# A change to a kernel

A Trainium2 kernel in raw Bass. Each change is traced through the code before it is run; then its result is given, and at the end why.

## The inputs

From the reference program:

~~~python
D_MODEL = 1024
BATCH = 1
SEQ = 512
DEPTH = 2
HEAD_DIM = 64
D_MIX = D_MODEL
N_META = 16
BLOCK = 128
PAD = BLOCK - N_META
ROPE_THETA = 500000.0
ROPE_DIM = HEAD_DIM // 4
NEG = -1e30
DSA_HEADS = 4
IDX_HEADS = 4
IDX_DIM = 64
TOPK_MAX = 256
FOX_HEADS = 4
GLA_HEADS = 4
GLA_DK = 64
GLA_DV = 128
GLA_RANK = 16
GLA_TAU = 16.0
GLA_CHUNK = 64
D_FF = ((8 * D_MODEL + 3 * 256 - 1) // (3 * 256)) * 256
IN_SPLITS = (
    DSA_HEADS * HEAD_DIM, HEAD_DIM, HEAD_DIM,
    IDX_HEADS * IDX_DIM, IDX_HEADS, IDX_DIM,
    FOX_HEADS * HEAD_DIM, FOX_HEADS * HEAD_DIM, FOX_HEADS * HEAD_DIM, FOX_HEADS,
    GLA_HEADS * GLA_DK, GLA_HEADS * GLA_DK, GLA_HEADS * GLA_DV, GLA_HEADS * GLA_DV, GLA_RANK,
)
N_IN = sum(IN_SPLITS)
kernel_name = 'hybrid_dsa_fox_gla_block'
_drawn_inputs = setup_inputs
def setup_inputs(seed: int = 0) -> dict:
    key = jax.random.key(seed)
    ks = jax.random.split(key, 16)
    f32 = jnp.float32
    def normal(k, shape, scale):
        return jax.random.normal(k, shape, f32) * scale
    def gain(k, shape):
        return 1.0 + 0.02 * jax.random.normal(k, shape, f32)
    return {
        'x': normal(ks[0], (BATCH, SEQ, D_MODEL), 1.0),
        'meta_tokens': normal(ks[1], (N_META, D_MODEL), 1.0),
        'attn_norm': gain(ks[2], (DEPTH, D_MODEL)),
        'w_in': normal(ks[3], (DEPTH, D_MODEL, N_IN), D_MODEL ** -0.5),
        'dsa_q_norm': gain(ks[4], (DEPTH, HEAD_DIM)),
        'dsa_k_norm': gain(ks[5], (DEPTH, HEAD_DIM)),
        'fox_q_norm': gain(ks[6], (DEPTH, HEAD_DIM)),
        'fox_k_norm': gain(ks[7], (DEPTH, HEAD_DIM)),
        'fox_f_bias': 2.0 + normal(ks[8], (DEPTH, FOX_HEADS), 0.1),
        'gla_gate_w2': normal(ks[9], (DEPTH, GLA_RANK, GLA_HEADS * GLA_DK), GLA_RANK ** -0.5),
        'gla_gate_b': normal(ks[10], (DEPTH, GLA_HEADS * GLA_DK), 0.1),
        'gla_out_norm': gain(ks[11], (DEPTH, GLA_DV)),
        'w_out': normal(ks[12], (DEPTH, D_MIX, D_MODEL), D_MIX ** -0.5),
        'ffn_norm': gain(ks[13], (DEPTH, D_MODEL)),
        'w_gate_up': normal(ks[14], (DEPTH, D_MODEL, 2 * D_FF), D_MODEL ** -0.5),
        'w_down': normal(ks[15], (DEPTH, D_FF, D_MODEL), D_FF ** -0.5),
    }
def setup_inputs(seed=0):
    import zlib
    import numpy as np
    out = dict(_drawn_inputs(seed))
    spreads = {}
    factors = {'dsa_q_norm': 8.0,
     'dsa_k_norm': 8.0,
     'fox_q_norm': 8.0,
     'fox_k_norm': 8.0,
     'gla_out_norm': 4.125}
    for name, (base, spread) in spreads.items():
        noise = np.random.default_rng([zlib.crc32(name.encode()), seed]).standard_normal(out[name].shape)
        drawn = base * np.exp(spread * noise) if base else spread * noise
        out[name] = jnp.asarray(drawn.astype(out[name].dtype))
    for name, factor in factors.items():
        out[name] = (out[name] * factor).astype(out[name].dtype)
    return out
~~~

## The kernel

This version passes the check below. Parts that the changes do not touch are left out, as marked.

~~~python
from contextlib import ExitStack
import numpy as np
import concourse.bass as bass
from concourse import mybir
F32 = mybir.dt.float32
F32R = mybir.dt.float32r
BF16 = mybir.dt.bfloat16
I32 = mybir.dt.int32
ALU = mybir.AluOpType
ACT = mybir.ActivationFunctionType
AX = mybir.AxisListType
DEPTH, D, SEQ, META = 2, 1024, 512, 16
NB = 5
BLK = -(-(META + SEQ) // NB)
N = -(-NB * BLK // 4) * 4
HALF = N // 2
# ... lines 17 to 28 left out
DKIK, IQ, SMALL, DQ, FQ, FK, FV, GQ, GK, GV, GG = 0, 1, 3, 4, 6, 8, 10, 12, 14, 16, 20
# ... lines 30 to 34 left out
ROW_DV, ROW_LR, ROW_FF, ROW_IW = 0, 64, 96, 100
# ... lines 36 to 38 left out
C_ID, C_ONE, C_BLK, C_ROT, C_COS, C_SIN = 0, 128, 256, 384, 512, 512 + N
C_CAU = C_SIN + N
C_TRI = C_CAU + QB
C_SEL = C_TRI + BLK
C_EPS = C_SEL + 4
C_EPS64 = C_EPS + 1
N_CST = C_EPS64 + 1
TOPK_ROUNDS = 1
STATS = 24
RING = 4
# ... lines 49 to 55 stand in the diff
    return slice(keys_to(i - 1) if i else 0, keys_to(i))
def rows_of(i):
    return slice(0, QB if i else META)
PE, ACTE, DVEE, POOLE, DMAE = "PE", "ACT", "DVE", "POOL", "DMA"
ENGINES = (PE, ACTE, DVEE, POOLE, DMAE)
# ... lines 61 to 74 left out
def act_us(columns, psum=False, pointer=False):
    return (0.17 if psum else 0.20) + columns / 1200 + (0.085 if pointer else 0)
def dve_us(columns, shared=False):
    return 0.16 + columns / 960 * (1.5 if shared else 1)
# ... lines 79 to 81 left out
NORM_ORDER = [DKIK, DQ, DQ + 1, FQ, FQ + 1, FK, FK + 1] + [GV + h for h in range(4)]
# ... lines 83 to 130 left out
PROJ_AT = [{s: n for n, s in enumerate(proj_halves(l))} for l in range(DEPTH)]
def work(l, step):
# ... lines 133 to 136 left out
    elif kind in ("logits", "turn", "values"):
        keys = keys_to(a[1])
    spreads = [(("spread", n), DMAE) for n in range(2)]
    def evicted(k):
        return (("proj", k, 1, PIECES - 1), DVEE)
    def turned(k):
        return (("turn_tile", k), ACTE)
    if kind == "proj":
        k, hf, p = a
# ... lines 146 to 149 left out
        if p == 0:
            if begins and k >= 2:
                first.append((("proj", k - 2, 1, PIECES - 1), ACTE))
            if q >= 3:
                first.append((("proj", *proj_halves(l)[q - 3], PIECES - 1), DVEE))
        if p == PIECES - 1 and begins and k >= 2:
            first.append((("proj", k - 2, 1, PIECES - 1), POOLE))
        out = [(PE, 8 * (0.0062 + 0.000439 * columns), first)]
        if p == PIECES - 1:
            out.append((DVEE, dve_us(columns), [(("prenorm", 0), ACTE)] + ([(("decays",), DVEE)] if k >= GG else [])))
            if hf == 1:
                out += [(ACTE, 1.06, [(step, PE)] + ([(("proj", k - 2, 1, PIECES - 1), DMAE)] if k >= 2 else [])),
                        (POOLE, 2.4, [(step, ACTE)]), (DMAE, 1.6, [(step, POOLE)])]
        return out
    if kind == "prenorm":
# ... lines 165 to 175 stand in the diff
        k = a[0]
        return [(DMAE, 1.3, [(("norm", k), DVEE) if k in NORMED else evicted(k)] + ([(("spread", 0), DMAE)] if k in ROPED[1] else []))]
    if kind == "rope":
        return [(PE, 0.9, [(("gather", k), DMAE) for k in ROPED[a[0]]]), (DVEE, 2 * dve_us(N, True) + dve_us(N), [])]
    if kind == "spread":
        return [(DMAE, 1.3 * len(ROPED[a[0]]), [(("rope", a[0]), DVEE)])]
    if kind == "split_k":
        return [(ACTE, 2 * act_us(NT), [(("spread", 0), DMAE)]), (DVEE, 2 * dve_us(NT, True), [])]
    if kind == "split_q":
        n = a[0]
        first = [(("spread", n // 4), DMAE)]
        if n in SPLIT_AFTER:
            first.append((("split_q", SPLIT_AFTER[n] - 1), DVEE))
# ... lines 189 to 223 left out
    if kind == "index":
        i, h = a
        n = 4 * (i - 1) + h
        cut = [keys] if keys <= 512 else [keys // 2] * 2
# ... lines 228 to 239 left out
    if kind == "logits":
        g, i, h = a
        u = HEADS[l].index(a)
        cut = [keys] if keys <= 512 else [keys // 2] * 2
        ready = ([(("part", FK + 1), ACTE), (("spread_sums",), POOLE), (("clear_even",), POOLE)] if g else
                 [(("split_k", 0), DVEE), (("split_q", 4 + h), DVEE)])
        before = []
# ... lines 247 to 326 left out
        for at in range(0, RING - width + 1):
# ... lines 328 to 333 left out
        before = {}
# ... lines 335 to 345 left out
    for chain in chains.values():
        before = {}
# ... lines 348 to 377 left out
BIAS = ({'gla_lo': -37.0, 'gla_att': 151.2, 'norm': 132.7, 'gla_out': 8.2, 'mixed': -31.8, 'gate': 1.2, 'index': 57.3, 'gla_mix': -328.9, 'choose': -44.8, 'proj': -42.0, 'scale': 32.6, 'gla_kv': 93.4, 'values': -31.0, 'turn_tile': 14.1, 'rope': 89.9, 'copies': 6.7, 'turn': 34.3, 'meta_turn': -6.1, 'fox': -43.2, 'back': -32.3, 'far_copies': -96.8, 'spread': 0.9, 'gather': 1.0, 'logits': -8.2, 'meta_values': 33.1, 'silu': -27.3, 'split_k': 0.2},
        {'prenorm': -41.2, 'gla_att': 98.7, 'gla_out': 368.1, 'mixed': -6.5, 'square': 103.6, 'gate': -19.3, 'out': -0.4, 'index': -12.3, 'gla_mix': -185.8, 'choose': -104.0, 'proj': -42.0, 'scale': 22.0, 'gla_kv': 44.1, 'values': -13.9, 'turn_tile': -12.7, 'clears': -77.3, 'copies': -62.0, 'turn': -7.7, 'meta_turn': 82.7, 'fox': -61.2, 'back': -28.1, 'logits': 19.8, 'meta_values': 22.3})
WINDOW = {PE: 0.15, ACTE: 0.1, DVEE: 0.1, POOLE: 0.0, DMAE: 0.0}
def plan(l, bias=None, start=9.0):
    bias = BIAS[l] if bias is None else bias
# ... lines 383 to 385 left out
    info, drains = {}, {("back",) + a: [(("spread_sums",), POOLE)] + [(("gate", t), PE) for t in range(2)] for a in ATTENDED[l]}
    for name, chain in chains.items():
# ... lines 388 to 395 left out
    at = {k: 0 for k in todo}
# ... lines 397 to 441 left out
        e, (t, _, name, key, place) = best
# ... lines 443 to 452 left out
        elif kind in AUX_KINDS and kind != "back" and e == EMPTIES.get(kind, ACTE):
# ... lines 454 to 462 left out
SQUARES = {k: n for n, k in enumerate(NORM_ORDER)}
NORMS = SQUARES
# ... lines 465 to 471 left out
PARTS = [(slice(0, CUT), slice(CUT, NT))] * (DEPTH - 1) + [(slice(META, META + SEQ),)]
class LayerSems:
# ... lines 474 to 479 stand in the diff
        self.job_done = [sem(f"job_done{b}_of{l}") for b in range(RING)]
        self.job_taken = [sem(f"job_taken{b}_of{l}") for b in range(RING)]
# ... lines 482 to 490 left out
        self.gate_ln = sem(f"gate_ln_of{l}")
        self.fox_ln = sem(f"fox_ln_of{l}")
# ... lines 493 to 521 left out
def hybrid_block(nc, hT, weights, params, consts, out):
    with ExitStack() as ctx:
        def sb(name, shape, dt=F32, scope=ctx):
            return scope.enter_context(nc.sbuf_tensor(name, shape, dt))
        def sem(name):
            return ctx.enter_context(nc.semaphore(name))
        h = sb("h", [128, KT, NT])
        xhi = sb("xhi", [128, KT, NT], F32R)
        xlo = sb("xlo", [128, KT, NT], F32R)
        raw = sb("raw", [128, 2, KT, 128])
        whi = sb("whi", [128, 2, KT, 128], F32R)
        wlo = sb("wlo", [128, 2, KT, 128], F32R)
# ... lines 534 to 541 stand in the diff
        xnb = sb("xnb", [128, 2, N])
        with ExitStack() as mixers:
            def mb(name, shape, dt=F32):
                return sb(name, shape, dt, mixers)
            with ExitStack() as split_output:
                mix_hi = sb("mix_hi", [128, KT, N], F32R, split_output)
                mix_lo = sb("mix_lo", [128, KT, N], F32R, split_output)
                q_keys = sb("q_keys", [128, N], F32R, split_output)
            feat = mb("feat", [128, N_PROJ, N])
            kk = mb("kk", [128, 4, N], F32R)
            q_split = mb("q_split", [128, 2, NT], F32R)
            k_fox = mb("k_fox", [128, 4, N])
            q_odd = mb("q_odd", [128, 2, N])
# ... lines 555 to 573 left out
        with ExitStack() as ffn:
            hhi = sb("hhi", [128, MF, NT], F32R, ffn)
            hlo = sb("hlo", [128, MF, NT], F32R, ffn)
            sg = sb("sg", [128, 2, NT], F32, ffn)
            hid = sb("hid", [128, 2, NT], F32, ffn)
# ... lines 579 to 581 left out
        ones_loaded = sem("ones_loaded")
        cst_loaded = sem("cst_loaded")
        h_loaded = [sem(f"h_loaded{k}") for k in range(KT)]
        sq_even = sem("sq_even")
        sq_odd = sem("sq_odd")
        raw_loaded = [sem("raw_loaded0"), sem("raw_loaded1")]
        hi_done = sem("hi_done")
# ... lines 589 to 594 stand in the diff
        layer = [LayerSems(sem, l) for l in range(DEPTH)]
        def cols(base, n, rows=slice(0, 128)):
            return cst[rows, base:base + n]
        def bank(b, n, rows=slice(0, 128)):
            return ps[rows, b * 512:b * 512 + n]
        def keys_at(b, n):
            return b * 512 + (512 - n // 2 if n > 512 else 0)
        def two_banks(b, n=HALF):
# ... lines 603 to 605 left out
        def wide(l, b):
            return two_banks(b, CUT) if len(PARTS[l]) == 2 else bank(b, SEQ)
# ... lines 608 to 624 left out
        def place(k):
            return PLACES.index(k)
# ... lines 627 to 630 left out
        def split_q(n):
# ... lines 632 to 636 left out
        fox_rows = slice(ROW_FF, ROW_FF + 4)
# ... lines 638 to 641 left out
        def _(sp):
# ... lines 643 to 649 left out
            sp.dma_start(cst[:, 0:C_BLK], consts[:, 0:C_BLK]).then_inc(ones_loaded, 16)
# ... lines 651 to 653 left out
            sp.dma_start(cst[:, C_BLK:], consts[:, C_BLK:]).then_inc(cst_loaded, 16)
# ... lines 655 to 659 left out
            for l in range(DEPTH):
                ev = layer[l]
                def proj(k, hf, p):
# ... lines 663 to 666 left out
                def gather(k):
                    n, at = group_rows(k)
# ... lines 669 to 682 left out
                do = dict(proj=proj, gather=gather, spread=spread)
# ... lines 684 to 689 left out
                if l < DEPTH - 1:
                    sp.dma_start(cst[:, C_COS:C_CAU], consts[:, C_COS:C_CAU]).then_inc(cst_loaded, 16)
# ... lines 692 to 699 left out
        def _(pool):
            pool.sem_inc(split_done, 2)
            def split_unit(n, b):
                pool.wait_ge(hi_done, n + 1)
                nc.gpsimd.tensor_tensor(wlo[:, b], raw[:, b], whi[:, b].bitcast(F32),
                                        ALU.subtract).then_inc(split_done, 1)
            for l in range(DEPTH):
                ev = layer[l]
                split, zeroed = [2 + l * UNITS], [0]
                def proj(k, hf, p):
# ... lines 710 to 718 left out
                def masks():
                    if l:
                        pool.wait_ge(half_done, 4 + 2 * l * UNITS)
                    pool.wait_ge(cst_loaded, 16)
# ... lines 723 to 725 left out
                    nc.gpsimd.tensor_copy(causal16[:, NT - QB:], cols(C_CAU, QB)).then_inc(ev.masks_ready, 1)
# ... lines 727 to 769 left out
                do = dict(proj=proj, masks=masks, clear_fox=clear_fox, spread_sums=spread_sums, clear_even=clear_even,
# ... lines 771 to 780 left out
        def _(pe):
            pe.sem_inc(half_done, 4)
            for l in range(DEPTH):
                ev, par = layer[l], par_all[:, l]
                ident, ones = cols(C_ID, 128), cols(C_ONE, 128)
# ... lines 786 to 817 left out
                def prenorm(which):
                    b0, done = job_begin(("prenorm", which))
                    if which == 0:
                        pe.wait_ge(h_done, l * KT + KT)
                    else:
                        pe.wait_ge(ev.summed, KT)
                    for hf, cut in enumerate(PARTS[l if which else 0]):
                        ins = nc.tensor.matmul(bank(b0 + hf, cut.stop - cut.start), ones, rstd[:, cut], start=True, stop=True)
                    ins.then_inc(done, 1)
                def first_halves():
                    halves_now = proj_halves(l)[:3 if l else 2]
                    x_first = l * (2 * KT)
                    pe.wait_ge(hi_done, l * UNITS + 1)
                    if l == 0:
                        b0, done = job_begin(("prenorm", 0))
                        for k in range(KT):
# ... lines 834 to 836 left out
                            if k == 0:
                                pe.wait_ge(ones_loaded, 16)
                            pe.wait_ge(sq_odd if k % 2 else sq_even, k // 2 + 1)
                            square = (rnb if k % 2 else sqb)[:, k // 2 % 2]
                            for hf, cut in enumerate(PARTS[0]):
                                ins = nc.tensor.matmul(bank(b0 + hf, CUT), ones, square[:, cut], start=(k == 0), stop=(k == KT - 1))
# ... lines 843 to 858 left out
                def proj(k, hf, p):
                    q, cut = PROJ_AT[l][(k, hf)], proj_cut(l, k, hf)
# ... lines 861 to 868 left out
                    if p < 2:
                        for n in range(p * KT // 2, (p + 1) * KT // 2):
                            if q == 0:
                                pe.wait_ge(x_ready, l * (2 * KT) + (n + 1))
                            nc.tensor.matmul(o, whi[:, k % 2, n], xhi[:, n, cut], start=(n == 0), stop=False)
                            nc.tensor.matmul(o, whi[:, k % 2, n], xlo[:, n, cut], start=False, stop=False)
                        return
                    if begins:
                        pe.wait_ge(split_done, l * UNITS + (k + 3))
                    for n in range(KT):
                        ins = nc.tensor.matmul(o, wlo[:, k % 2, n], xhi[:, n, cut], start=False, stop=(n == KT - 1))
# ... lines 880 to 890 stand in the diff
                    pe.wait_ge(ev.packed[n], 32 * len(ROPED[n]))
                    m = 32 * len(ROPED[n])
                    for hf in range(2):
                        ins = nc.tensor.matmul(bank(b0 + hf, HALF, slice(0, m)), cols(C_ROT, m, slice(0, m)),
                                               xnb[0:m, 0, hf * HALF:(hf + 1) * HALF], start=True, stop=True)
                    ins.then_inc(done, 1)
                def turn_tile(k):
                    b0, done = job_begin(("turn_tile", k))
                    pe.wait_ge(ev.feat_ready, 2 * k + 2)
                    if k >= GV:
# ... lines 901 to 933 left out
                def index(i, hd):
# ... lines 935 to 938 left out
                    split_products(slice(0, QB), keys_at(b0, n), n, split_q(hd)[:, tokens_of(i)], 1).then_inc(done, 1)
                def logits(g, i, hd):
                    b0, done = job_begin(("logits", g, i, hd))
                    n = keys_to(i)
                    at = keys_at(b0, n)
                    if g == 0:
                        pe.wait_ge(ev.key_split, 4)
                        pe.wait_ge(ev.query_split, 4 + hd + 1)
                        split_products(rows_of(i), at, n, split_q(4 + hd)[:, tokens_of(i)], 0).then_inc(done, 1)
# ... lines 948 to 979 left out
                def meta_turn(g, i):
# ... lines 981 to 983 left out
                    nc.tensor.transpose(bank(b0, rows), p_meta[0:rows, GROUPS[l][(g, i)] % 2].rearrange("p h c -> p (h c)"),
                                        cols(C_ID, rows, slice(0, rows))).then_inc(done, 1)
# ... lines 986 to 1012 left out
                def gla_out(c):
                    b0, done = job_begin(("gla_out", c))
                    wait_taken(("gla_att", c))
                    if c == 0:
                        for t in range(4):
                            wait_taken(("turn_tile", GV + t))
# ... lines 1019 to 1028 left out
                def gla_kv(c):
                    b0, done = job_begin(("gla_kv", c))
                    if c == 0:
                        for t in range(2):
                            wait_taken(("turn_k", t))
                        for t in range(4):
                            wait_taken(("turn_tile", GV + t))
# ... lines 1036 to 1061 left out
                do = dict(prenorm=prenorm, proj=proj, norm=norm, rope=rope, turn_tile=turn_tile, turn_k=turn_k, gate=gate,
                          index=index, logits=logits, turn=turn, values=values, meta_turn=meta_turn,
                          meta_values=meta_values, back=back, gla_att=gla_att,
                          gla_out=gla_out, gla_kv=gla_kv, out=out)
# ... lines 1066 to 1109 left out
        def _(act):
# ... lines 1111 to 1115 left out
            def x_high(k, gain, of=slice(0, NT)):
                nc.scalar.activation(xhi[:, k, of], h[:, k, of], ACT.Copy, scale=gain).then_inc(xhi_ready, 1)
            def square_of(k, slot, of=slice(0, NT)):
                return nc.scalar.activation(sqb[:, slot, of], h[:, k, of], ACT.Square)
            def round_slot(b):
                return nc.scalar.activation(whi[:, b], raw[:, b], ACT.Copy).then_inc(hi_done, 1)
# ... lines 1122 to 1133 left out
            for l in range(DEPTH):
# ... lines 1135 to 1142 left out
                def chain(ins):
                    own[0] += 1
                    ins.then_inc(ev.act_step, 1)
                    act.wait_ge(ev.act_step, own[0])
                def wait_done(job):
                    p, n = turn_of(l, job)
                    act.wait_ge(ev.job_done[p], n)
                    return 4 + p, ev.job_taken[p], n
                def rsqrt_mean(job, count, dst, m=None, times64=False):
                    b0, taken, n = wait_done(job)
                    nc.scalar.activation(halves(dst) if m is None else tokens(m, dst), two_banks(b0) if m is None else wide(m, b0), ACT.Ln,
                                         bias=eps64 if times64 else eps, scale=(64.0 if times64 else 1.0) / count).then_inc(taken, 1)
                    act.wait_ge(taken, n)
                def prenorm(which):
                    act.wait_ge(cst_loaded, 16)
                    m = l if which else 0
                    rsqrt_mean(("prenorm", which), D, rstd[:], m)
                    nc.scalar.activation(rstd[:, TOKENS[m]], rstd[:, TOKENS[m]], ACT.Exp, scale=-0.5).then_inc(ev.rstd_ready, 1)
                def proj(k, hf, p):
                    round_unit(k + 2, k % 2)
                def square(k):
                    n = SQUARES[k]
                    if k < GV:
                        act.wait_ge(ev.feat_ready, 2 * k + 2)
# ... lines 1167 to 1175 stand in the diff
                        act.wait_ge(ev.normed, n - 1)
                    dst = rnb[:, n % 2]
                    rsqrt_mean(("norm", k), 64 if k < GV else 128, dst, times64=k in (DQ, DQ + 1, FQ, FQ + 1))
                    nc.scalar.activation(dst, dst, ACT.Exp, scale=-0.5).then_inc(ev.rn_ready, 1)
                def split_k(m):
                    act.wait_ge(ev.spread[0], 16 * 6)
                    for hh in (m, 1 - m):
                        nc.scalar.activation(kk[head_rows(hh), 2 * m, 0:NT], feat[head_rows(m), place(DKIK), 0:NT],
                                             ACT.Copy).then_inc(ev.key_hi, 1)
                def split_q_hi(n):
# ... lines 1186 to 1192 left out
                    nc.scalar.activation(split_q(n)[r], feat[r, place(k), 0:NT], ACT.Copy).then_inc(ev.query_hi, 1)
                def turned(b0, rows=BLK):
                    return ps[0:rows, b0 * 512:b0 * 512 + NB * 128].rearrange("p (i c) -> p i c", i=NB)
                def turn_tile(k):
# ... lines 1197 to 1208 left out
                    else:
                        ins = nc.scalar.activation(v_gla[:, :, (k - GV) * 128:(k - GV + 1) * 128], turned(b0), ACT.Copy)
                    ins.then_inc(taken, 1)
                def turn_k(t):
                    b0, taken, _ = wait_done(("turn_k", t))
                    nc.scalar.activation(k_gla[:, :, t * 128:(t + 1) * 128], turned(b0), ACT.Copy).then_inc(taken, 1)
                def gate(t):
                    b0, taken, _ = wait_done(("gate", t))
                    nc.scalar.activation(halves(feat[:, place(GG + 2 + t)]), two_banks(b0), ACT.Identity,
                                         bias=par[:, P_GB + t:P_GB + t + 1]).then_inc(taken, 1)
                def gate_log():
                    for t in range(2):
                        p, n = turn_of(l, ("gate", t))
                        act.wait_ge(ev.job_taken[p], n)
                    e = feat[:, pair(GG)]
                    chain(nc.scalar.activation(e, feat[:, pair(GG + 2)], ACT.Abs))
                    chain(nc.scalar.activation(e, e, ACT.Exp, scale=-1.0))
                    nc.scalar.activation(e, e, ACT.Ln, bias=cols(C_ONE, 1)).then_inc(ev.gate_ln, 1)
                def gate_exp():
                    act.wait_ge(ev.decay_arg, 1)
                    nc.scalar.activation(coef[:, :, 0:NB - 1], coef[:, :, 0:NB - 1], ACT.Exp, scale=1.0 / TAU).then_inc(ev.decay_exp, 1)
                    act.wait_ge(ev.decay_arg, 2)
                    e, d = feat[:, pair(GG)], feat[:, pair(GG + 2)]
                    chain(nc.scalar.activation(e, d, ACT.Exp, scale=1.0 / TAU))
                    nc.scalar.activation(d, d, ACT.Exp, scale=-1.0 / TAU).then_inc(ev.decay_exp, 1)
                def part(k):
                    act.wait_ge(ev.normed, NORMS[k] + 1)
                    if k < FK:
                        nc.scalar.activation(q_odd[64:128, k - FQ], feat[64:128, place(k)], ACT.Copy).then_inc(ev.parted, 1)
                        return
                    for hd in (2 * (k - FK), 2 * (k - FK) + 1):
                        r = head_rows(hd)
                        nc.scalar.activation(k_fox[r, hd], feat[r, place(k)], ACT.Copy).then_inc(ev.parted, 1)
                def even_q():
                    act.wait_ge(ev.decayed, 1)
                    act.wait_ge(ev.parted, 6)
                    nc.scalar.activation(feat[0:64, pair(FK)], feat[0:64, pair(GQ)], ACT.Copy).then_inc(ev.even_q_ready, 1)
                def fox_log():
# ... lines 1247 to 1249 left out
                    chain(nc.scalar.activation(fox_gate(), fox_gate(), ACT.Identity, bias=par[fox_rows, P_FB:P_FB + 1]))
                    act.wait_ge(ev.spread[1], 16 * 4)
                    f = xnb[fox_rows, 0]
                    chain(nc.scalar.activation(f, fox_gate(), ACT.Abs))
                    chain(nc.scalar.activation(f, f, ACT.Exp, scale=-1.0))
                    nc.scalar.activation(f, f, ACT.Ln, bias=cols(C_ONE, 1, fox_rows)).then_inc(ev.fox_ln, 1)
                def index(i, hd):
                    b0, taken, _ = wait_done(("index", i, hd))
                    n = INDEX[(i, hd)]
                    if n >= 2:
                        act.wait_ge(ev.index_used, n - 1)
                    nk = keys_to(i)
                    at = keys_at(b0, nk)
                    nc.scalar.activation(relu[:, n % 2, 0:nk], ps[:, at:at + nk], ACT.Relu,
                                         scale=1.0 / 16).then_inc(taken, 1)
                def logits(g, i, hd):
# ... lines 1266 to 1272 left out
                    ins = nc.scalar.activation(p_meta[rows, grp % 2, hd, 0:META], probs[rows, u % 3, 0:META], ACT.Exp,
                                               bias=stat[rows, 0, w:w + 1], scale=-1.0)
# ... lines 1275 to 1278 left out
                def turn(g, i, hd):
# ... lines 1280 to 1283 left out
                    nc.scalar.activation(probs_t[:, t % 2, 0:i].rearrange("p j q -> p (j q)"), bank(b0, i * QB), ACT.Copy).then_inc(taken, 1)
                def meta_turn(g, i):
# ... lines 1286 to 1289 left out
                    nc.scalar.activation(p_meta_t[:, n % 2, rows], bank(b0, rows.stop), ACT.Copy).then_inc(taken, 1)
                def gla_out(c):
                    b0, taken, _ = wait_done(("gla_out", c))
                    for a in range(2):
                        ins = nc.scalar.activation(feat[:, place(GV + a):place(GV + a) + 3:2, block_of(c)], bank(b0 + a, 2 * BLK)
                                                   .rearrange("p (h t) -> p h t", h=2), ACT.Copy)
                    ins.then_inc(taken, 1)
                def silu(hd):
                    act.wait_ge(ev.feat_ready, 2 * (GG + hd) + 2)
                    if hd >= 2:
                        act.wait_ge(ev.silu_done, hd - 1)
                    else:
                        act.wait_ge(ev.fox_ready, 1)
                        act.wait_ge(ev.spread[1], 16 * 4)
                    s = xnb[:, hd % 2]
                    chain(nc.scalar.activation(s, feat[:, place(GG + hd)], ACT.Exp, scale=-1.0))
                    chain(nc.scalar.activation(s, s, ACT.Ln, bias=cols(C_ONE, 1)))
                    nc.scalar.activation(s, s, ACT.Exp, scale=-1.0).then_inc(ev.sigmoid_ready, 1)
                def mixed(g, i):
                    b0, _, _ = wait_done(("back", g, i))
                    if g:
                        act.wait_ge(ev.sums_spread, 4)
                        for t in range(2):
                            wait_done(("gate", t))
                    nc.scalar.activation(mix_hi[:, 2 * g:2 * g + 2, tokens_of(i)],
                                         bank(b0, 2 * QB).rearrange("p (t q) -> p t q", t=2)[:, :, rows_of(i)], ACT.Copy).then_inc(ev.mixed_hi, 1)
                def gla_mix(hd):
                    act.wait_ge(ev.gla_mixed, hd + 1)
                    nc.scalar.activation(mix_hi[:, 4 + hd], feat[:, place(GG + hd)], ACT.Copy).then_inc(ev.gla_hi, 1)
                do = dict(prenorm=prenorm, proj=proj, square=square, norm=norm, split_k=split_k, split_q=split_q_hi, part=part, even_q=even_q,
                          turn_tile=turn_tile,
                          turn_k=turn_k, gate=gate, gate_log=gate_log, gate_exp=gate_exp, fox_log=fox_log,
                          index=index, logits=logits, turn=turn, meta_turn=meta_turn, mixed=mixed,
                          gla_out=gla_out, silu=silu, gla_mix=gla_mix)
# ... lines 1324 to 1326 left out
                for m in range(KT):
# ... lines 1328 to 1332 left out
                    else:
                        wait_done(("norm", GV + 3))
                    square_of(m, m % 2, of).then_inc(ev.sq_ready, 1)
                prenorm(1)
                nc.scalar.preload_act_table_set("silu_and_others")
                with act.Fori(0, MF // 2) as j:
                    for b in range(2):
# ... lines 1340 to 1344 left out
                        nc.scalar.activation(hhi[:, bass.ds(j * 2 + b, 1), of].rearrange("p a t -> p (a t)"),
                                             hid[:, b, of], ACT.Copy).then_inc(ev.hhi_ready, 1)
                nc.scalar.preload_act_table_set("natural_log_exp_and_others")
                for m in range(KT):
# ... lines 1349 to 1351 left out
                    if l < DEPTH - 1:
                        x_high(m, par[:, P_NEXT + m:P_NEXT + m + 1])
                        act.wait_ge(h_done, l * KT + (KT + m - 1))
                        square_of(m, m % 2).then_inc(ev.sq_ready, 1)
        @block.vector
        def _(dve):
            def x_low(k, gain, n, of=slice(0, NT)):
                dve.wait_ge(xhi_ready, n + 1)
                nc.vector.scalar_tensor_tensor(xlo[:, k, of], h[:, k, of], gain, xhi[:, k, of].bitcast(F32), ALU.mult,
                                               ALU.subtract).then_inc(x_ready, 1)
# ... lines 1362 to 1370 left out
            for l in range(DEPTH):
# ... lines 1372 to 1374 left out
                def chain(ins):
                    own[0] += 1
                    ins.then_inc(ev.dve_step, 1)
                    dve.wait_ge(ev.dve_step, own[0])
# ... lines 1379 to 1382 left out
                def wait_done(job):
                    p, n = turn_of(l, job)
                    dve.wait_ge(ev.job_done[p], n)
                    return 4 + p, ev.job_taken[p], n
                def proj(k, hf, p):
# ... lines 1388 to 1392 left out
                    cut = proj_cut(l, k, hf)
                    nc.vector.tensor_tensor(feat[:, place(k), cut], bank(PROJ_AT[l][(k, hf)] % 3, cut.stop - cut.start), rstd[:, cut],
                                            ALU.mult).then_inc(ev.feat_ready, 2 if proj_first(l, k) else 1)
                def norm(k):
# ... lines 1397 to 1399 left out
                    if k < GV:
                        rows = slice(0, 64) if k == DKIK else slice(0, 128)
                        g = NORMED[k]
                        nc.vector.scalar_tensor_tensor(feat[rows, place(k)], feat[rows, place(k)], par[rows, g:g + 1], rnb[rows, n % 2],
                                                       ALU.mult, ALU.mult).then_inc(ev.normed, 1)
                    else:
# ... lines 1406 to 1411 stand in the diff
                    rows = slice(0, 32 * len(ROPED[n]))
                    x, other = xnb[rows, 0], xnb[rows, 1]
                    nc.vector.tensor_tensor(halves(other), two_banks(b0)[rows], halves(cols(C_SIN, N, rows)), ALU.mult).then_inc(taken, 1)
                    chain(nc.vector.tensor_tensor(x, x, cols(C_COS, N, rows), ALU.mult))
                    dve.wait_ge(taken, m)
                    nc.vector.tensor_tensor(x, x, other, ALU.add).then_inc(ev.roped, 1)
                def split_k(m):
                    dve.wait_ge(ev.key_hi, 4 - 2 * m)
                    r = head_rows(m)
                    for hh in (m, 1 - m):
                        nc.vector.tensor_tensor(kk[head_rows(hh), 2 * m + 1, 0:NT], feat[r, place(DKIK), 0:NT],
                                                kk[r, 2 * m, 0:NT].bitcast(F32), ALU.subtract).then_inc(ev.key_split, 1)
                def split_q_lo(n):
# ... lines 1425 to 1427 left out
                    nc.vector.tensor_tensor(split_q(n)[head_rows(1 - hh)], feat[r, place(k), 0:NT], split_q(n)[r].bitcast(F32),
                                            ALU.subtract).then_inc(ev.query_split, 1)
                def gate_log():
                    e, z = feat[:, pair(GG)], feat[:, pair(GG + 2)]
                    dve.wait_ge(ev.gate_ln, 1)
# ... lines 1433 to 1443 left out
                    nc.vector.tensor_tensor(coef[:, :, 0:NB - 1], coef[:, :, 0:NB - 1], mid[:, :, 1:NB], ALU.add).then_inc(ev.decay_arg, 1)
# ... lines 1445 to 1452 left out
                def fox_log():
                    dve.wait_ge(ev.fox_ln, 1)
                    chain(nc.vector.scalar_tensor_tensor(xnb[fox_rows, 1], fox_gate(), 0.0, xnb[fox_rows, 0], ALU.min,
                                                         ALU.subtract))
                    nc.vector.tensor_tensor_scan(fox_gate(), xnb[fox_rows, 1], xnb[fox_rows, 1], 0.0, ALU.add, ALU.min).then_inc(ev.fox_ready, 1)
                def decays():
# ... lines 1459 to 1466 left out
                def index(i, hd):
# ... lines 1468 to 1491 left out
                def topk(i, r0):
# ... lines 1493 to 1497 left out
                def lowest(i):
# ... lines 1499 to 1523 left out
                def logits(g, i, hd):
# ... lines 1525 to 1538 left out
                    at = keys_at(b0, nk)
# ... lines 1540 to 1552 left out
                def mixed(g, i):
# ... lines 1554 to 1556 left out
                    nc.vector.tensor_tensor(mix_lo[:, tiles, tokens_of(i)],
                                            bank(b0, 2 * QB).rearrange("p (t q) -> p t q", t=2)[:, :, rows_of(i)],
                                            mix_hi[:, tiles, tokens_of(i)].bitcast(F32), ALU.subtract).then_inc(taken, 1)
                def gla_att(c):
                    b0, taken, _ = wait_done(("gla_att", c))
                    if c >= 2:
                        wait_done(("gla_out", c - 2))
# ... lines 1564 to 1568 left out
                def gla_kv(c):
                    b0, taken, n = wait_done(("gla_kv", c))
                    if c:
                        wait_done(("gla_out", c - 1))
# ... lines 1573 to 1592 left out
                def gla_mix(hd):
                    dve.wait_ge(ev.silu_done, 4)
                    nc.vector.tensor_tensor(feat[:, place(GG + hd)], feat[:, place(GV + hd)], feat[:, place(GG + hd)], ALU.mult).then_inc(ev.gla_mixed, 1)
                def gla_lo(hd):
                    dve.wait_ge(ev.gla_mixed, hd + 1)
# ... lines 1598 to 1604 stand in the diff
                    do[step[0]](*step[1:])
                of = TOKENS[l]
                chain(nc.vector.memset(rstd[:], 0.0))
                for m in range(KT):
# ... lines 1609 to 1612 left out
                    dve.wait_ge(ev.sq_ready, len(SQUARES) + m + 1)
                    if m:
                        dve.wait_ge(ev.summed, m)
                    nc.vector.tensor_tensor(rstd[:, of], rstd[:, of], sqb[:, m % 2, of], ALU.add).then_inc(ev.summed, 1)
                dve.wait_ge(ev.rstd_ready, 2)
                with dve.Fori(0, MF // 2) as j:
                    for b in range(2):
# ... lines 1620 to 1629 left out
                        nc.vector.tensor_tensor(hlo[:, bass.ds(j * 2 + b, 1), of].rearrange("p a t -> p (a t)"), hid[:, b, of],
                                                hhi[:, bass.ds(j * 2 + b, 1), of].rearrange("p a t -> p (a t)").bitcast(F32),
                                                ALU.subtract).then_inc(ev.hid_ready, 1)
                if l < DEPTH - 1:
                    chain(nc.vector.memset(rstd[:], 0.0))
                for m in range(KT):
# ... lines 1636 to 1642 left out
                    dve.wait_ge(ev.sq_ready, len(SQUARES) + KT + m + 1)
                    dve.wait_ge(h_done, l * KT + (KT + m))
                    nc.vector.tensor_tensor(rstd[:], rstd[:], sqb[:, m % 2, 0:NT], ALU.add).then_inc(h_done, 1)
# ... lines 1646 to 1650 left out
def lay_out_weights(w_in, w_out, w_gate_up, w_down):
    edges = np.cumsum([0, 256, 64, 64, 256, 4, 64, 256, 256, 256, 4, 256, 256, 512, 512, 16])
    names = ("dq", "dk", "dv", "iq", "iw", "ik", "fq", "fk", "fv", "ff", "gq", "gk", "gv", "gg", "lr")
    at = {n: slice(edges[i], edges[i + 1]) for i, n in enumerate(names)}
    stream = np.zeros((STREAM, 128, D), w_in.dtype)
    out = stream[:DEPTH * UNITS].reshape(DEPTH, UNITS, 128, D)
    for l in range(DEPTH):
        small = np.zeros((D, 128), w_in.dtype)
        for name, row in (("dv", ROW_DV), ("lr", ROW_LR), ("ff", ROW_FF), ("iw", ROW_IW)):
            part = w_in[l][:, at[name]]
# ... lines 1661 to 1688 left out
def shape_constants():
# ... lines 1690 to 1693 left out
    c[64:, C_BLK + 64:C_BLK + 128] = 1
    half = 8
    inv = np.power(np.float32(500000.0), -np.arange(half, dtype=np.float32) * np.float32(2.0) / np.float32(16))
    ang = np.arange(N, dtype=np.float32)[None, :] * inv.astype(np.float32)[:, None]
    for r in range(128):
        c[r, C_COS:C_COS + N] = np.cos(ang[r % half])
        c[r, C_SIN:C_SIN + N] = np.sin(ang[r % half])
        c[r ^ half, C_ROT + r] = 1 if r // half % 2 else -1
# ... lines 1702 to 1704 left out
    c[:BLK, C_TRI:C_TRI + BLK] = q[None, :] >= q[:, None]
    for hd in range(4):
        for row in (0, 64):
            c[row + hd, C_SEL + hd] = -1
    c[:, C_EPS] = EPS
    c[:, C_EPS64] = 64 * EPS
    return c
def kernel(x, meta_tokens, attn_norm, w_in, dsa_q_norm, dsa_k_norm, fox_q_norm, fox_k_norm, fox_f_bias, gla_gate_w2,
           gla_gate_b, gla_out_norm, w_out, ffn_norm, w_gate_up, w_down):
    import concourse.bacc as bacc
    from concourse.bass_utils import run_bass_kernel_spmd
    a = np.asarray
# ... lines 1717 to 1730 left out
~~~

## The check

Each version is built for the chip and then run in the instruction-level simulator with its race detector on. The run must end, and the outputs must be finite and agree with the reference within bounds. A version can fail by a data race, a semaphore race, a deadlock, NaN or inf, wrong values, a read of memory that it has not written, or a refusal by the build. The simulator fills memory that was never written with NaN and refuses most reads of bytes that still belong to an earlier tile.

## Change 1, to the kernel above

~~~diff
--- before.py
+++ after.py
@@ -49,7 +49,7 @@
 PLACES = (IQ, IQ + 1, SMALL, FV, GV, GV + 1, GV + 2, GV + 3, DQ, DQ + 1, FQ, FQ + 1, GG, GG + 1, GG + 2, GG + 3,
           DKIK, FK, FK + 1, FV + 1, GQ, GQ + 1, GK, GK + 1)
 NORMED = {DKIK: P_DK, DQ: P_DQ, DQ + 1: P_DQ, FQ: P_FQ, FQ + 1: P_FQ, FK: P_FK, FK + 1: P_FK}
-ATTEND_ORDER = [(0, 0), (1, 0), (0, 1), (1, 4), (0, 2), (1, 3), (0, 3), (1, 2), (0, 4), (1, 1)]
+ATTEND_ORDER = [(0, 0), (1, 0), (0, 1), (1, 1), (0, 2), (1, 2), (0, 3), (1, 3), (0, 4), (1, 4)]
 def keys_to(i):
     return META + QB * i
 def tokens_of(i):
@@ -165,11 +165,11 @@
         return [(PE, 0.9, [(("proj", *proj_halves(l)[0], PIECES - 1), PE)]), (ACTE, 1.35, [])]
     if kind == "square":
         k, n = a[0], NORM_ORDER.index(a[0])
-        return [(ACTE, act_us(N), [(("gla_out", NB - 1), ACTE) if k >= GV else evicted(k)] +
-                 ([(("norm", NORM_ORDER[n - 2]), PE)] if n >= 2 else []))]
+        return [(ACTE, 2 * act_us(N), [(("gla_out", NB - 1), ACTE) if k >= GV else evicted(k)] +
+                 ([(("norm", NORM_ORDER[n - 1]), PE)] if n else [])), (DVEE, dve_us(N, True), [])]
     if kind == "norm":
         k, n = a[0], NORM_ORDER.index(a[0])
-        return [(PE, 0.9, [(("square", k), ACTE)]),
+        return [(PE, 0.49, [(("square", k), DVEE)]),
                 (ACTE, act_us(N, True, True) + act_us(N), [(("norm", NORM_ORDER[n - 2]), DVEE)] if n >= 2 else []),
                 (DVEE, dve_us(N, True), [] if k >= GV else [evicted(k)])]
     if kind == "gather":
@@ -474,6 +474,8 @@
     def __init__(self, sem, l):
         self.masks_ready = sem(f"masks_ready_of{l}")
         self.sq_ready = sem(f"sq_ready_of{l}")
+        self.sq_whole = sem(f"sq_whole_of{l}")
+        self.sq_split = sem(f"sq_split_of{l}")
         self.summed = sem(f"summed_of{l}")
         self.rstd_ready = sem(f"rstd_ready_of{l}")
         self.feat_ready = sem(f"feat_ready_of{l}")
@@ -534,8 +536,13 @@
         with ExitStack() as split_tables:
             sb("before_tables", [128, C_COS], F32, split_tables)
             q_tables = sb("q_tables", [128, 2, N], F32R, split_tables)
+        with ExitStack() as rounded_ones:
+            sb("before_ones", [128, C_ONE], F32, rounded_ones)
+            ones_r = sb("ones_r", [128, C_ROT - C_ONE], F32R, rounded_ones)
         cst = sb("cst", [128, N_CST])
         par_all = sb("par_all", [128, DEPTH, N_PAR])
+        with ExitStack() as split_squares:
+            sq_parts = sb("sq_parts", [128, 2, N], F32R, split_squares)
         sqb = sb("sqb", [128, 2, N])
         rnb = sb("rnb", [128, 2, N])
         rstd = sb("rstd", [128, NT])
@@ -589,6 +596,7 @@
         split_done = sem("split_done")
         half_done = sem("half_done")
         xhi_ready = sem("xhi_ready")
+        ones_rounded = sem("ones_rounded")
         x_ready = sem("x_ready")
         h_done = sem("h_done")
         stored = sem("stored")
@@ -880,11 +888,13 @@
                     ins.then_inc(half_done, 2 if proj_first(l, k) else 1)
                 def norm(k):
                     b0, done = job_begin(("norm", k))
-                    pe.wait_ge(ev.sq_ready, SQUARES[k] + 1)
-                    lhs = cols(C_BLK, 128) if k < GV else ones
+                    pe.wait_ge(ones_rounded, 1)
+                    pe.wait_ge(ev.sq_split, SQUARES[k] + 1)
+                    at = C_BLK - C_ONE if k < GV else 0
                     for hf in range(2):
-                        ins = nc.tensor.matmul(bank(b0 + hf, HALF), lhs,
-                                               sqb[:, SQUARES[k] % 2, hf * HALF:(hf + 1) * HALF], start=True, stop=True)
+                        for part in range(2):
+                            ins = nc.tensor.matmul(bank(b0 + hf, HALF), ones_r[:, at:at + 128],
+                                                   sq_parts[:, part, hf * HALF:(hf + 1) * HALF], start=(part == 0), stop=(part == 1))
                     ins.then_inc(done, 1)
                 def rope(n):
                     b0, done = job_begin(("rope", n))
@@ -1167,9 +1177,14 @@
                     else:
                         p, m = turn_of(l, ("gla_out", NB - 1))
                         act.wait_ge(ev.job_taken[p], m)
-                    if n >= 2:
-                        wait_done(("norm", NORM_ORDER[n - 2]))
-                    nc.scalar.activation(sqb[:, n % 2], feat[:, place(k)], ACT.Square).then_inc(ev.sq_ready, 1)
+                    if n:
+                        wait_done(("norm", NORM_ORDER[n - 1]))
+                    elif l == 0:
+                        act.wait_ge(cst_loaded, 16)
+                        act.wait_ge(ones_loaded, 16)
+                        nc.scalar.activation(ones_r[:], cst[:, C_ONE:C_ROT], ACT.Copy).then_inc(ones_rounded, 1)
+                    nc.scalar.activation(sqb[:, 0], feat[:, place(k)], ACT.Square).then_inc(ev.sq_whole, 1)
+                    nc.scalar.activation(sq_parts[:, 1], feat[:, place(k)], ACT.Square).then_inc(ev.sq_ready, 1)
                 def norm(k):
                     n = NORMS[k]
                     if n >= 2:
@@ -1406,6 +1421,11 @@
                         nc.vector.scalar_tensor_tensor(feat[:, place(k)], feat[:, place(k)], par[:, P_GO:P_GO + 1], rnb[:, n % 2],
                                                        ALU.mult, ALU.mult).then_inc(ev.normed, 1)
                     dve.wait_ge(ev.normed, n + 1)
+                def square(k):
+                    n = SQUARES[k]
+                    dve.wait_ge(ev.sq_whole, n + 1)
+                    dve.wait_ge(ev.sq_ready, n + 1)
+                    nc.vector.tensor_tensor(sq_parts[:, 0], sqb[:, 0], sq_parts[:, 1].bitcast(F32), ALU.subtract).then_inc(ev.sq_split, 1)
                 def rope(n):
                     b0, taken, m = wait_done(("rope", n))
                     dve.wait_ge(cst_loaded, 16 * (l + 1))
@@ -1598,7 +1618,7 @@
                     dve.wait_ge(ev.gla_hi, hd + 1)
                     nc.vector.tensor_tensor(mix_lo[:, 4 + hd], feat[:, place(GG + hd)], mix_hi[:, 4 + hd].bitcast(F32),
                                             ALU.subtract).then_inc(ev.gla_split, 1)
-                do = dict(proj=proj, norm=norm, rope=rope, split_k=split_k, split_q=split_q_lo, gate_log=gate_log, fox_log=fox_log, decays=decays, index=index, topk=topk, lowest=lowest,
+                do = dict(proj=proj, square=square, norm=norm, rope=rope, split_k=split_k, split_q=split_q_lo, gate_log=gate_log, fox_log=fox_log, decays=decays, index=index, topk=topk, lowest=lowest,
                           select=select, logits=logits, scale=scale, mixed=mixed, gla_att=gla_att, gla_kv=gla_kv,
                           silu=silu, gla_mix=gla_mix, gla_lo=gla_lo)
                 for step in ORDER[l][DVEE]:
~~~

### Trace

1. Inventory.
- `ATTEND_ORDER`: the group-1 blocks go from 0,4,3,2,1 to 0,1,2,3,4.
- `work`: `square` gains a DVE entry and its PE dependence moves from norm n-2 to norm n-1; `norm` on PE now follows `square` on DVE.
- `LayerSems`: `sq_whole` and `sq_split` per layer. Global: `ones_rounded`.
- SBUF: `ones_r` (F32R, 256 columns) in a closed scope just before `cst`; `sq_parts` (F32R, 2xN) in a closed scope just before `sqb`.
- PE `norm`: two F32R matmuls per half instead of one F32 matmul.
- ACT `square`: one-time rounding of the ones, then two Squares.
- DVE `square`: new subtraction, registered in `do`.

2. Sizes. BLK = ceil(528/5) = 106, so NB*BLK = 530, N = 532 and HALF = 266. `before_ones` spans columns 0..127, so `ones_r` lies exactly on `cst[:, 128:384]`, that is, C_ONE up to C_ROT. `q_tables` begins at C_COS = 512, so the two do not meet. `sq_parts` has the bytes of `sqb`: part 0 is slot 0 and part 1 is slot 1. Neither scope outgrows its successor, so no space is added.

3. Does rounding the ones in place race with a reader? Before it, PE reads `ones` in the layer-0 square sums. ACT rounds inside `square(DKIK)` after `feat_ready` >= 2. DVE makes that increment only after using `rstd`, which ACT wrote after `job_done` of prenorm. PE increments that job after its last `ones` read, and the Trainium skill's TensorE page says matmuls complete in program order. That chain orders those reads before the write.

4. The other half of the range, 256..383, comes from the second constant DMA. ACT waits both `cst_loaded` 16 and `ones_loaded` 16, so both are full. The reload between layers covers only C_COS:C_CAU. The values 0 and 1 survive rounding, so a later F32 use of `ones` sees the same numbers.

5. Later readers of these bytes. PE `norm` waits `ones_rounded` >= 1, incremented once; layer 1 finds it still 1. ACT reads `cols(C_ONE, 1)` as bias in `gate_log`, `fox_log` and `silu`, and a same-engine read needs completion. `fox_log` waits `spread[1]`, downstream of the DQ norms, hence of PE work behind `ones_rounded`. For `gate_log`, ACT will ordinarily have passed `wait_done(("norm", DKIK))`, but the full order is in lines left out. `silu` waits `fox_ready`. Unprinted uses of C_ONE on other engines cannot be checked.

6. Trip n = 0 (DKIK). ACT writes `sqb[:, 0]` (sq_whole 1) and rounded `sq_parts[:, 1]` (sq_ready 1). DVE waits both at 1 and writes slot 0 = slot 0 minus slot 1, giving sq_split 1. Input and output coincide element for element, with no shift, so no element is read after being replaced. Both SBUF inputs start at partition 0. PE waits sq_split 1 and reads both slots.

7. Trip n = 1 (DQ). Both slots are rewritten. Is PE finished? `if n: wait_done(("norm", NORM_ORDER[n - 1]))` waits for the DKIK matmuls, which themselves followed the DVE subtraction. That covers the PE reads, the DVE read and the DVE write. Trip n = 5 (FK) repeats this with counts 6. At n = 10 (GV+3), ACT additionally waits norm GV+2; all counts reach 11.

8. First use in each layer, with no norm wait. In layer 0, even squares in `sqb` were read by PE before prenorm was signalled, which step 3 orders. In layer 1, the final `sqb` additions by DVE increment `h_done`; PE prenorm waits l*KT+KT, and ACT `square` sits behind the projection result. Slots 0 and 1 are both free then.

9. Handover to the FFN. `square_of(m, m % 2, of)` has the visible branch `wait_done(("norm", GV + 3))`, which covers both slots. DVE waits `len(SQUARES) + m + 1` on `sq_ready`; that semaphore still gains exactly 11 from squares, because the first Square goes to `sq_whole`. No count shifts.

10. Can the new PE-DVE-ACT loop deadlock? Suppose ACT issues square n+1 before norm n. Square n+1 waits PE norm n, which waits DVE square n; DVE square n needs only ACT square n. Even with DVE holding square n+1 ahead of norm n, this unwinds. The printed `work` entries state the same dependences, so the planner sees them; its body is left out.

11. Operands. `ones_r` and `sq_parts` are both F32R, written as F32R by ACT or DVE. Each matmul outputs 266 columns in one bank, with `start` on part 0 and `stop` on part 1. Two parts accumulate in a bank, then the next half goes to `b0 + 1`, so no open group is cleared. High plus low restores the square closely; ones and zeros are exact.

12. Does ascending group 1 destroy something still needed? `mix_hi`/`mix_lo` lie over `feat`: `mixed` for g = 1 writes places 2,3 (SMALL, FV) and 10,11 (FQ) at tokens of i. A key-side read of SMALL by (1, 2) after (1, 1) was mixed would be harmful. But `mixed` first waits `sums_spread` 4 and both gate jobs, and keys sit in `k_fox`. FQ is used as queries of the block itself.

13. Rings for the attention. `turn_of`, `HEADS.index` and `GROUPS` supply numbers from the order; for i = 4, 528 keys still take two banks, and `turn` copies only `0:i`. Some neighbours (lines 948 to 979, 1525 to 1552) are left out, so a hidden dependence on block 4 coming early cannot be excluded. Nothing printed shows one.

14. Five more semaphores are added; the total cannot be formed from printed lines.

15. Weighing. The riskiest access is the reuse of both `sqb` slots on every square, closed by `wait_done(("norm", NORM_ORDER[n - 1]))` together with `pe.wait_ge(ev.sq_split, SQUARES[k] + 1)`. In-place rounding of the ones is closed through `feat_ready` and `ones_rounded`. The residual risk is the reordered attention in unprinted lines. The forecast is a pass.

Verdict before the run: it passes the check (chance of passing: 80 in 100).

### Result

The version read memory that it had not written, or went out of bounds.

~~~text
RuntimeError: Attempt to read data for sbuf tensor cst (id: 16) accessed memory that's potentially conflicting with
  - ones_r (line 527, 
~~~

## Trying a fix

The message refuses a read made through `cst` of bytes held by `ones_r`; it is cut after that name, so the reader is not shown. `ones_r` covers C_ONE to C_ROT, columns 128 to 383. `nc.scalar.activation(ones_r[:], cst[:, C_ONE:C_ROT], ACT.Copy)` hands them to `ones_r` for good; equal values do not matter. Yet `prenorm(1)` still reads `ones`, and `gate_log`, `fox_log` and `silu` read `cols(C_ONE, 1)`. The added `ones_r` overlay is the fault. This repair is to leave C_ONE to `cst` while PE gets a rounded operand. Retyping each reader would miss any in left-out lines. Only `norm` visibly uses C_BLK, so `ones_r` can take those 128 columns: block ones for `k < GV`, full ones afterwards, both rebuilt from C_ONE in each layer.

~~~diff
--- before.py
+++ after.py
@@ -538,6 +538,6 @@
             q_tables = sb("q_tables", [128, 2, N], F32R, split_tables)
         with ExitStack() as rounded_ones:
-            sb("before_ones", [128, C_ONE], F32, rounded_ones)
-            ones_r = sb("ones_r", [128, C_ROT - C_ONE], F32R, rounded_ones)
+            sb("before_ones", [128, C_BLK], F32, rounded_ones)
+            ones_r = sb("ones_r", [128, C_ROT - C_BLK], F32R, rounded_ones)
         cst = sb("cst", [128, N_CST])
         par_all = sb("par_all", [128, DEPTH, N_PAR])
@@ -889,10 +889,9 @@
                 def norm(k):
                     b0, done = job_begin(("norm", k))
-                    pe.wait_ge(ones_rounded, 1)
+                    pe.wait_ge(ones_rounded, 5 * l + (4 if k < GV else 5))
                     pe.wait_ge(ev.sq_split, SQUARES[k] + 1)
-                    at = C_BLK - C_ONE if k < GV else 0
                     for hf in range(2):
                         for part in range(2):
-                            ins = nc.tensor.matmul(bank(b0 + hf, HALF), ones_r[:, at:at + 128],
+                            ins = nc.tensor.matmul(bank(b0 + hf, HALF), ones_r[:],
                                                    sq_parts[:, part, hf * HALF:(hf + 1) * HALF], start=(part == 0), stop=(part == 1))
                     ins.then_inc(done, 1)
@@ -1183,5 +1182,11 @@
                         act.wait_ge(cst_loaded, 16)
                         act.wait_ge(ones_loaded, 16)
-                        nc.scalar.activation(ones_r[:], cst[:, C_ONE:C_ROT], ACT.Copy).then_inc(ones_rounded, 1)
+                    if n == 0:
+                        for r in (slice(0, 64), slice(64, 128)):
+                            for c in (slice(0, 64), slice(64, 128)):
+                                nc.scalar.activation(ones_r[r, c], cst[r, C_ONE:C_ONE + 64], ACT.Copy,
+                                                     scale=1.0 if r == c else 0.0).then_inc(ones_rounded, 1)
+                    elif k == GV:
+                        nc.scalar.activation(ones_r[:], cols(C_ONE, 128), ACT.Copy).then_inc(ones_rounded, 1)
                     nc.scalar.activation(sqb[:, 0], feat[:, place(k)], ACT.Square).then_inc(ev.sq_whole, 1)
                     nc.scalar.activation(sq_parts[:, 1], feat[:, place(k)], ACT.Square).then_inc(ev.sq_ready, 1)
~~~

C_ONE is never written through `ones_r`, so its readers keep their bytes. Each layer adds four increments, then one: PE waits for 4 and 5, then 9 and 10. The rewrite at GV follows `wait_done` of norm FK+1, and layer 1's rebuild follows norm GV+3, so PE has finished reading. No space is added. The remaining risks are a left-out reader of C_BLK and a second fault in the reordered attention; both look smaller than the chance of a pass. Chance of passing: 80 in 100.

The patched version passed the check.

The run confirms that the refusal goes away once `ones_r` leaves C_ONE to `cst`, and that no second fault follows; the patched version was not run on a chip. The patch cures the fault. It gives up the single copy: each layer now issues five, and the block ones loaded at C_BLK are overwritten before `norm` uses them. The attention order and the split squares stay.

## Why change 1 failed

The rule that decides is the stated check: it refuses a read of bytes that still belong to another tile, and equal values or correct semaphores do not change who holds them. Before the change, no second tensor was written over C_ONE up to C_ROT, so each reader found them under `cst`.

The repair satisfies ownership tracking rather than correcting a value, since the old columns hold the same ones and zeros before and after the copy. A chip reads addresses, not tensor names, so the refused reads should do no harm there (not run).

The trace in hindsight. Step 4's "a later F32 use of `ones` sees the same numbers" is true of the values but was not enough: it did not ask under which name the bytes were last written. Step 5 then listed `cols(C_ONE, 1)` in `gate_log`, `fox_log` and `silu`, reads of the refused kind, but asked only about completion order. Step 2 had already placed `ones_r` exactly on `cst[:, 128:384]`, and step 4 had noted that the reload misses that range. Put together with the check printed before the run, these give the failure.

Step 3 looked only at reads before the rounding, so the later `prenorm` calls, which still pass `ones`, were never tested for ownership. Step 15 called the overlay closed through `feat_ready` and `ones_rounded`; those semaphores order accesses but do not give the bytes back to `cst`. It also placed the residual risk in the attention order, which the patched version keeps.

The `sq_parts` overlay differs: each later `sqb` read follows a fresh write under `sqb`.

To carry over. When a new tensor is laid over part of a live one and written, list every later read of the shared bytes under the old name and find a rewrite of them under that name before it; equal values and correct semaphores do not satisfy this checker.
